# A change to a kernel

A Trainium2 kernel in raw Bass. Each change is traced through the code before it is run; then its result is given, and at the end why.

## The inputs

From the reference program:

~~~python
D_MODEL = 1024
BATCH = 1
SEQ = 256
DEPTH = 2
DEC_BATCH = 1
DEC_SEQ = 32
PAST_LEN = 256
CHUNK = 64
Q_BLOCK = 128
N_A_LAYERS = DEPTH // 2
N_B_LAYERS = DEPTH - N_A_LAYERS
MLA_HEADS = 12
QK_NOPE_DIM = 64
QK_ROPE_DIM = 32
V_HEAD_DIM = 64
Q_LORA = 384
KV_LORA = 256
ROPE_BASE = 10000.0
DIFF_HEADS = 6
DIFF_DIM = 64
MEM_LEN = 256
MEM_HEADS = 4
MEM_DIM = 64
MEM_WIDTH = MEM_HEADS * MEM_DIM
MAIN_WIDTH = MLA_HEADS * V_HEAD_DIM
MIX_WIDTH = MAIN_WIDTH + MEM_WIDTH
A_IN = Q_LORA + KV_LORA + QK_ROPE_DIM + MEM_WIDTH
B_Q = DIFF_HEADS * 2 * DIFF_DIM
B_IN = B_Q + MEM_WIDTH
B_V = DIFF_HEADS * 2 * DIFF_DIM
NUM_BUCKETS = 32
MAX_DISTANCE = 128
N_EXPERTS = 16
N_GROUPS = 4
EXPERTS_PER_GROUP = N_EXPERTS // N_GROUPS
TOP_K = 2
D_EXPERT = 512
DN_ALPHA = (2 * DEPTH) ** 0.25
DN_BETA = (8 * DEPTH) ** -0.25
EPS = 1e-6
kernel_name = 'yoco_mla_diffattn_grouped_moe_stream_step'
~~~

The reference program's inputs, by name, type and shape:

~~~text
x_prompt: float32 [1, 256, 1024]
x_sample: float32 [1, 32, 1024]
cache_mla_ckv: float32 [1, 1, 256, 256]
cache_mla_kpe: float32 [1, 1, 256, 32]
cache_diff_k: float32 [1, 256, 6, 2, 64]
cache_diff_v: float32 [1, 256, 6, 128]
cache_mem_k: float32 [2, 1, 256, 4, 64]
cache_mem_v: float32 [2, 1, 256, 4, 64]
mem_prompt: float32 [1, 256, 1024]
w_in_a: float32 [1, 1024, 928]
q_norm_g: float32 [1, 384]
kv_norm_g: float32 [1, 256]
w_uq: float32 [1, 384, 1152]
w_ukv: float32 [1, 256, 1536]
w_in_b: float32 [1, 1024, 1024]
w_kv_shared: float32 [1024, 1536]
lambda_q1: float32 [1, 64]
lambda_k1: float32 [1, 64]
lambda_q2: float32 [1, 64]
lambda_k2: float32 [1, 64]
diff_norm_g: float32 [1, 128]
rel_bias: float32 [32, 6]
w_mem_kv: float32 [2, 1024, 512]
w_out: float32 [2, 1024, 1024]
ln1_g: float32 [2, 1024]
ln1_b: float32 [2, 1024]
ln2_g: float32 [2, 1024]
ln2_b: float32 [2, 1024]
router_w: float32 [1024, 16]
router_bias: float32 [16]
expert_w_gate: float32 [2, 16, 1024, 512]
expert_w_up: float32 [2, 16, 1024, 512]
expert_w_down: float32 [2, 16, 512, 1024]
~~~

## The kernel

This version passes the check below. Parts that the changes do not touch are left out, as marked.

~~~python
import math
from contextlib import ExitStack
import numpy as np
import concourse.bass as bass
from concourse import mybir
F32 = mybir.dt.float32
I32 = mybir.dt.int32
BF16 = mybir.dt.bfloat16
U32 = mybir.dt.uint32
ALU = mybir.AluOpType
ACT = mybir.ActivationFunctionType
AX = mybir.AxisListType
D = 1024
SEQ, DEC, PAST, MEM = 256, 32, 256, 256
NT = SEQ + DEC
NK = SEQ + PAST + DEC
DEPTH = 2
CHUNK = 64
P = 128
KC = D // P
AH, NOPE, ROPE, VD = 12, 64, 32, 64
QKD = NOPE + ROPE
QL, KVL = 384, 256
BH, BD = 6, 64
BQ = BH * 2 * BD
MH, MD = 4, 64
MW = MH * MD
MAIN = AH * VD
A_IN = QL + KVL + ROPE + MW
NE, NG, EPG, FE = 16, 4, 4, 512
CAP = 64
PASSES = -(-NT // CAP)
PACK = 2 * NT
XGW = PACK + CAP
ROWS = NE * CAP
ALPHA = (2 * DEPTH) ** 0.25
EPS = 1e-6
MASKED = -1e30
LAM_INIT = 0.8 - 0.6 * math.exp(-0.3 * 1)
TOKS = [(0, P), (P, P), (2 * P, DEC)]
KEYS = [(0, P), (P, P), (2 * P, P), (3 * P, P), (4 * P, DEC)]
SAMPLE_KEY = SEQ
NSK = PAST + DEC
BIAS_D0 = SEQ + DEC - 1
BIAS_W = BIAS_D0 + P
BIAS_ROWS = P + 2
CONST = {}
# ... lines 48 to 52 left out
CONST_W = _at
def shape_constants():
    c = np.zeros((P, CONST_W), np.float32)
    def put(name, rows, value):
        a, n = CONST[name]
        c[rows, a:a + n] = value
# ... lines 59 to 86 left out
def encoder_step(nc, ins, outs):
    ctx = ExitStack()
    with ctx:
        def sem(name):
            return ctx.enter_context(nc.semaphore(name))
        ARENA = 52900
        arena = ctx.enter_context(nc.sbuf_tensor("arena", [P, ARENA], F32))
        class Region:
            def __init__(self, start, end=ARENA):
                self.at, self.end = start, end
            def cut(self, *dims):
                n = int(np.prod(dims))
                v = arena[:, self.at:self.at + n]
                self.at += n
                assert self.at <= self.end, (self.at, self.end)
                if len(dims) == 2:
                    v = v.rearrange("p (a b) -> p a b", a=dims[0])
                elif len(dims) == 3:
                    v = v.rearrange("p (a b c) -> p a b c", a=dims[0], b=dims[1])
                return v
        SLOT = 4096
# ... lines 108 to 111 left out
        const = base.cut(CONST_W)
# ... lines 113 to 119 left out
        lam_s = base.cut(8)
# ... lines 121 to 127 left out
        row_inv = base.cut(3, 4)
        gates = base.cut(2, 3)
        flag = ctx.enter_context(nc.sbuf_tensor("flag", [1, 1], I32))
        starts = ctx.enter_context(nc.sbuf_tensor("starts", [1, PASSES * NE], I32))
        out_row = ctx.enter_context(nc.sbuf_tensor("out_row", [P, 2 * 3], U32))
        def cst(name, rows=slice(0, P)):
            a, n = CONST[name]
            return const[rows, a:a + n]
        ident, ones, tri = cst("ident"), cst("ones"), cst("tri")
        Z = base.at
        za = Region(Z)
        mix = za.cut(3, D)
# ... lines 140 to 167 left out
        kd_feat = zb.cut(BH, NK)
        qd_feat = zb.cut(BH, NT)
        qm1_feat = zb.cut(2, NT)
        bias_p = zb.cut(BH, 384)
        bias_s = zb.cut(3, NSK)
        prob1 = zb.cut(2, 2, 384)
# ... lines 174 to 221 left out
        bank = [ctx.enter_context(nc.psum_tensor(f"bank{i}", [P, 512], F32)) for i in range(8)]
        bias_dram = nc.dram_tensor("bias_rows", (BH, BIAS_ROWS, BIAS_W), F32, kind="Internal").ap()
        y_dram = nc.dram_tensor("expert_rows", (PASSES * ROWS, D), F32, kind="Internal").ap()
# ... lines 225 to 237 left out
        act_own = sem("act_own"); dve_own = sem("dve_own"); pool_own = sem("pool_own")
# ... lines 239 to 244 left out
        o_ready = sem("o_ready"); o_copied = sem("o_copied")
# ... lines 246 to 266 left out
        OV = ("ov_w", "ov_pk", "ov_xg", "ov_gu", "ov_sig", "ov_h", "ov_ht", "ov_htc", "ov_y", "ov_yc", "ov_st", "ov_dve")
# ... lines 268 to 284 left out
        def emptied(n):
            return evac[order[n]], order[:n + 1].count(order[n])
        def ring_bank(n):
            return bank[RING0 + n % RING]
        def mine(name, who):
            a = job0[name]
            s = dict(stages)[name]
            return [(k, a + k) for k in range(len(s)) if s[k] == who]
        def job_end(name):
            return job0[name] + len(dict(stages)[name])
        steps = [[("mp", h) for h in range(MH)] + [("ms", 0)]
                 + [s for g in range(3) for s in [("ap", 4 * g + k) for k in range(4)] + [("as", g)]],
                 [("mp", h) for h in range(MH)] + [("ms", 0)] + [("dp", h) for h in range(BH)]
                 + [("ds", g) for g in range(3)]]
        SEGS = {"mp": [(0, 256), (256, 512)], "ap": [(0, 128), (128, 384)], "dp": [(0, 128), (128, 384)]}
        BLOCKS = {"mp": [(0, 0, 0), (0, 1, 128), (1, 0, 256), (1, 1, 384)],
                  "ap": [(0, 0, 0), (1, 0, 128), (1, 1, 256)], "dp": [(0, 0, 0), (1, 0, 128), (1, 1, 256)]}
        NS = [len(s) for s in steps]
        def s_bank(n, m=0):
            return bank[((0, 1, 4), (5, 6, 7))[m][n % 3]]
        T_LAG, O_LAG = 2, 3
# ... lines 306 to 317 left out
        def wait_if(eng, s, value):
            if not isinstance(value, int) or value > 0:
                eng.wait_ge(s, value)
        class Own:
            def __init__(self, eng, own):
                self.eng, self.own, self.n, self.last = eng, own, {}, None
            def __call__(self, ins, s=None):
                s = self.own if s is None else s
                self.n[s.name] = self.n.get(s.name, 0) + 1
                ins.then_inc(s, 1)
                self.last = (s, self.n[s.name])
            def settle(self):
                self.eng.wait_ge(*self.last)
        @block.sync
        def _(sp):
            def load_mem(l):
                sp.dma_start(w_mem[l], ins["w_mem_kv"][l].rearrange("(p k) f -> p k f", k=KC)).then_inc(w_in[f"mem{l}"], 16)
            def store_mem(l, k, v):
                for o, src in (("k", k), ("v", v)):
                    sp.dma_start(outs[f"new_mem_{o}_prompt"][l, 0].rearrange("(t p) h d -> p t (h d)", p=P), src).then_inc(out_mem, 16)
# ... lines 338 to 354 left out
            def half_loads(name, src, after):
                sp.wait_ge(proj_ready, job_end(after))
                v = src.rearrange("(p k) f -> p k f", k=KC)
                for i in range(2):
                    sp.dma_start(w_out[i], v[:, 4 * i:4 * i + 4, :]).then_inc(w_in[name], 16)
            def load_up(l, e, buffer, s):
                for u, name in enumerate(("expert_w_gate", "expert_w_up")):
                    src = ins[name][l][bass.ds(e, 1)].rearrange("o (p k) f -> (o p) k f", k=KC)
                    sp.dma_start(buffer[:, u], src).then_inc(s, 16)
            def load_down(l, e, j, s):
                src = ins["expert_w_down"][l].rearrange("e (h p c) n -> e p h c n", h=2, c=2)
                for h in range(2):
                    sp.dma_start(dn[j][:, h], src[bass.ds(e, 1), :, h].rearrange("o p c n -> (o p) c n")).then_inc(s, 16)
            def experts(l, before_gu0, before_down, before_gu1):
# ... lines 369 to 372 left out
                load_down(l, 1, 1, dn_in[1])
                sp.wait_ge(o_ready, sum(NS[:l + 1]))
                load_up(l, 1, gu_one, one_in)
                sp.wait_ge(proj_ready, job_end(before_gu1))
                load_up(l, 2, gu[1], gu_in[1])
                def following(i, last=False):
                    sp.wait_ge(gu_ready[0 if isinstance(i, int) and i == 1 else 1], i + 8 * l)
                    load_up(l, 2 * i + 1, gu[0], gu_in[0])
                    sp.wait_ge(y_ready[0], i + 8 * l)
                    load_down(l, 2 * i, 0, dn_in[0])
                    if not last:
                        sp.wait_ge(gu_ready[0], i + 8 * l + 1)
                        load_up(l, 2 * i + 2, gu[1], gu_in[1])
                    sp.wait_ge(y_ready[1], i + 8 * l)
                    load_down(l, 2 * i + 1, 1, dn_in[1])
# ... lines 388 to 407 left out
            def load_kvs(c):
                kvs = ins["w_kv_shared"].rearrange("(p k) f -> p k f", k=KC)
                sp.dma_start(w_kvs[c], kvs[:, :, 512 * c:512 * (c + 1)]).then_inc(w_in["kvs"], 16)
# ... lines 411 to 431 left out
            def skewed(first_query, heads, rows, cols):
                a = BIAS_D0 - first_query
                v = flat[heads, a:a + P * (BIAS_W - 1)].rearrange("h (q w) -> q h w", w=BIAS_W - 1)
                return v[0:rows, :, 0:cols]
            sp.dma_start(bias_p[:, :, 0:P], skewed(0, slice(0, BH), P, P)).then_inc(bias_p_in, 16)
            sp.dma_start(bias_p[:, :, P:3 * P], skewed(P, slice(0, BH), P, 2 * P)).then_inc(bias_p_in, 16)
            for j in range(4):
                sp.dma_start(bias_s[32 * j:32 * j + 32], skewed(SEQ, slice(j // 2, BH, 2), DEC, NSK)).then_inc(bias_p_in, 16)
# ... lines 440 to 446 left out
            experts(1, "qd", "kvs", "outs1")
            for t, (a, n) in enumerate(TOKS):
                sp.wait_ge(ln_done, 9 + t + 1)
                dst = outs["y_prompt"][0, a:a + n] if t < 2 else outs["y_sample"][0]
# ... lines 451 to 456 left out
        def _(pe):
            mm, tr = nc.tensor.matmul, nc.tensor.transpose
            job = [0]
            def fill(name=None):
                n = job[0]
                if name:
                    assert job0[name] == n, (name, n, job0[name])
                if n >= RING:
                    pe.wait_ge(*emptied(n - RING))
                job[0] += 1
                return ring_bank(n)
            def to_features(name, src, ready, before):
                for t in range(3):
                    if ready is not None:
                        pe.wait_ge(ready, before + t + 1)
                    tile_to_features(name if t == 0 else None, src, t)
            def tile_to_features(name, src, t):
                n = TOKS[t][1]
                per = 4 if t < 2 else 8
                for k0 in range(0, KC, per):
                    b = fill(name if k0 == 0 else None)
                    for k in range(per):
                        last = tr(b[:, k * n:(k + 1) * n], src[0:n, t, k0 + k::KC], ident[0:n, 0:n])
                    last.then_inc(proj_ready, 1)
            def attention(l):
                s0 = sum(NS[:l])
                def scores(n):
                    kind, h = steps[l][n]
                    if n >= 3:
                        pe.wait_ge(exp_done, s0 + n - 2)
                    b = s_bank(n)
                    if kind in ("mp", "ms"):
                        q, kt = (qm_feat, mem_kt) if l == 0 else (qm1_feat, mem_kt1)
                    if kind == "mp":
                        r = slice(64 * (h % 2), 64 * (h % 2) + 64)
                        for qt in range(2):
                            last = mm(b[:, 256 * qt:256 * qt + 256], q[r, h // 2, P * qt:P * qt + P],
                                      kt[r, 0, h // 2, :], start=True, stop=True)
                    elif kind == "ms":
                        for j in range(4):
                            r = slice(64 * (j % 2), 64 * (j % 2) + 64)
                            last = mm(b[32 * j:32 * j + 32, 0:MEM], q[r, j // 2, SEQ:NT], kt[r, 1, j // 2, :],
                                      start=True, stop=True, tile_position=(64 * (j % 2), 32 * j))
                    elif kind == "ap":
                        g, hh = (h // 4) % 2, h % 4
                        for qt in range(2):
                            a, z = SEGS[kind][qt]
                            last = mm(b[:, a:z], q_feat[0:QKD, hh, P * qt:P * qt + P],
                                      k_feat[0:QKD, g, hh, 0:z - a], start=True, stop=True)
                    elif kind == "as":
                        for j in range(4):
                            last = mm(b[32 * j:32 * j + 32, 0:NSK], q_feat[0:QKD, j, SEQ:NT],
                                      k_feat[0:QKD, h % 2, j, SAMPLE_KEY:NK], start=True, stop=True,
                                      tile_position=(0, 32 * j))
                    elif kind == "dp":
                        for m in range(2):
                            b = s_bank(n, m)
                            for qt in range(2):
                                a, z = SEGS[kind][qt]
                                last = mm(b[:, a:z], qd_feat[64 * m:64 * m + 64, h, P * qt:P * qt + P],
                                          kd_feat[64 * m:64 * m + 64, h, 0:z - a], start=True, stop=True)
                    elif kind == "ds":
                        for j in range(4):
                            m, hd = j % 2, 2 * h + j // 2
                            last = mm(b[32 * j:32 * j + 32, 0:NSK], qd_feat[64 * m:64 * m + 64, hd, SEQ:NT],
                                      kd_feat[64 * m:64 * m + 64, hd, SAMPLE_KEY:NK], start=True, stop=True,
                                      tile_position=(64 * m, 32 * j))
                    last.then_inc(scores_ready, 1)
                def turn(n):
                    kind, h = steps[l][n]
                    pe.wait_ge(probs_ready, s0 + n + 1)
                    if s0 + n >= 1:
                        pe.wait_ge(pt_copied, s0 + n)
                    p = prob[:, n % 2, :] if l == 0 else prob1[:, n % 2].rearrange("p a b -> p (a b)")
                    b = bank[2]
                    if kind in BLOCKS:
                        for i, (qt, kt, c) in enumerate(BLOCKS[kind]):
                            last = tr(b[:, P * i:P * i + P], p[:, c:c + P], ident)
                    else:
                        nk = MEM if kind == "ms" else NSK
                        for c in range(0, nk, P):
                            w = min(P, nk - c)
                            last = tr(b[0:w, c:c + P], p[:, c:c + w], ident)
                    last.then_inc(pt_ready, 1)
                def values(n):
                    kind, h = steps[l][n]
                    pe.wait_ge(pt_copied, s0 + n + 1)
                    if s0 + n >= 1:
                        pe.wait_ge(o_copied, s0 + n)
                    pt = (prob_t if l == 0 else prob1_t)[:, n % 2, :]
                    mv, smv = (mem_v, smem_v) if l == 0 else (mem_v1, smem_v1)
                    b = bank[3]
                    w = {"mp": MD, "ap": VD, "dp": 2 * BD}.get(kind)
                    if kind in BLOCKS:
                        v = mv if kind == "mp" else v_all
                        for qt in range(2):
                            mine_ = [(i, kt) for i, (q, kt, c) in enumerate(BLOCKS[kind]) if q == qt]
                            for i, kt in mine_:
                                last = mm(b[:, qt * w:(qt + 1) * w], pt[:, P * i:P * i + P], v[:, kt, h * w:(h + 1) * w],
                                          start=(i, kt) == mine_[0], stop=(i, kt) == mine_[-1])
                    elif kind == "ds":
                        for m in range(2):
                            for c in range(3):
# ... lines 560 to 565 left out
                    else:
                        nk, v, c0, h0 = (MEM, smv, 0, 0) if kind == "ms" else (NSK, v_all, 2, 4 * h)
                        nc_ = -(-nk // P)
                        for c in range(nc_):
                            for j in range(4):
                                k = min(P, nk - c * P)
                                last = mm(b[DEC * j:DEC * (j + 1), 0:64], pt[0:k, P * c + 32 * j:P * c + 32 * j + 32],
                                          v[0:k, c0 + c, (h0 + j) * 64:(h0 + j + 1) * 64],
                                          start=c == 0, stop=c == nc_ - 1, tile_position=(0, DEC * j))
                    last.then_inc(o_ready, 1)
                for n in range(NS[l] + O_LAG):
                    if l == 0 and n < NS[0] and n >= 5 and (n - 5) % 5 == 0:
# ... lines 578 to 588 left out
            def keys_queries(g):
# ... lines 590 to 601 left out
                for hh in range(4):
# ... lines 603 to 610 left out
                    mm(b[NOPE:QKD, 0:NT], cst("rot", slice(NOPE, QKD)), q_feat[NOPE:QKD, hh, :], start=True, stop=True,
                       tile_position=(64, 64)).then_inc(proj_ready, 1)
            def project_out(l):
                pe.wait_ge(w_in[f"out{l}"], 32)
# ... lines 615 to 634 left out
                def logits(t):
                    a, n = TOKS[t]
                    for k in range(KC):
                        last = mm(bank[0][0:n, NE * t:NE * (t + 1)], x_feat[:, k, a:a + n], router_w[:, k, :],
                                  start=k == 0, stop=k == KC - 1)
                    return last
# ... lines 641 to 664 left out
            def expert_pack(j, at):
                for k in range(KC):
                    for t, (a, n) in enumerate(TOKS):
                        for s in range(3):
                            last = mm(bank[5 + j][:, CAP * k:CAP * (k + 1)], x_part[0:n, s, t, k::KC],
                                      pick[0:n, t, bass.ds(at, CAP)], start=(t, s) == (0, 0), stop=(t, s) == (2, 2))
                return last
            def expert_up(j, w):
                for k in range(KC):
                    for half in range(2):
                        last = mm(bank[j][64 * half:64 * half + 64, :].rearrange("p (u f) -> p u f", u=2),
                                  xg[:, j, k, :], w[:, :, k, 256 * half:256 * half + 256],
                                  start=k == 0, stop=k == KC - 1, tile_position=(0, 64 * half))
                return last
            def expert_turn(j):
                for c in range(2):
                    last = tr(bank[2][:, P * c:P * c + P], hid[:, j, c::2], ident)
                return last
            def expert_down(j):
                for half in range(2):
                    for c in range(2):
                        for n in range(2):
                            last = mm(bank[3 + j][64 * n:64 * n + 64, :], hid_t[:, j, c, 64 * half:64 * half + 64],
                                          dn[j][:, half, c, 512 * n:512 * n + 512],
                                      start=(half, c) == (0, 0), stop=(half, c) == (1, 1), tile_position=(0, 64 * n))
                return last
            def experts(l):
                def pack(i, j):
                    at = pe.value_load(starts[0:1, bass.ds(2 * i + j, 1)], min_val=0, max_val=PACK)
                    expert_pack(j, at).then_inc(packed[j], 1)
                def up(i, j):
                    start = isinstance(i, int) and i == 0
                    if start and j:
                        w = gu_one
                        pe.wait_ge(one_in, 32 * l + 32)
                    elif start or j:
                        w = gu[0]
                        pe.wait_ge(gu_in[0], 32 * i + 256 * l + 32)
                    else:
                        w = gu[1]
                        pe.wait_ge(gu_in[1], 32 * i + 224 * l)
                    pe.wait_ge(xg_ready[j], i + 8 * l + 1)
                    expert_up(j, w).then_inc(gu_ready[j], 1)
                def down(i, j):
                    at = i + 8 * l
                    pe.wait_ge(h_ready[j], at + 1)
                    expert_turn(j).then_inc(ht_ready[j], 1)
                    pe.wait_ge(ht_copied[j], at + 1)
                    pe.wait_ge(dn_in[j], 32 * i + 256 * l + 32)
                    wait_if(pe, y_copied[j], at)
                    expert_down(j).then_inc(y_ready[j], 1)
                def pair(i, last=False):
                    up(i, 1)
                    if not last:
                        pack(i + 1, 0)
                    down(i, 0)
                    if not last:
                        up(i + 1, 0)
                        pack(i + 1, 1)
                    down(i, 1)
                pe.wait_ge(pick_ready, l + 1)
                pe.wait_ge(rest_ready, 6 * l + 6)
                expert_pack(0, 0).then_inc(packed[0], 1)
                up(0, 0)
                pe.wait_ge(starts_ready, l + 1)
                pack(0, 1)
                pair(0)
                with pe.Fori(1, NE // 2 - 1) as i:
                    pair(i)
                pair(NE // 2 - 1, last=True)
                more = pe.value_load(flag[0:1, 0:1], min_val=0, max_val=1)
                with pe.If(more > 0):
                    o = ov[l]
# ... lines 738 to 749 left out
            def memory_features(name, src):
                for t in range(2):
                    for k0 in (0, 4):
                        b = fill(name if (t, k0) == (0, 0) else None)
                        for k in range(4):
                            last = tr(b[:, P * k:P * k + P], src[:, t, k0 + k::KC], ident)
                        last.then_inc(proj_ready, 1)
            def memory_kv(name, feat, w):
                for t in range(2):
                    b = fill(name if t == 0 else None)
                    for k in range(KC):
                        last = mm(b[:, :], feat[:, k, P * t:P * t + P], w[:, k, :], start=k == 0, stop=k == KC - 1)
                    last.then_inc(proj_ready, 1)
# ... lines 763 to 766 left out
            b = fill("bias")
            mm(b[0:BH, 0:BIAS_W], rel_tab[0:32, :], onehot[0:32, :], start=True, stop=True).then_inc(proj_ready, 1)
            pe.wait_ge(x_in, 32)
            to_features("x0", x_tok, None, 0)
# ... lines 771 to 823 left out
            mm(b[NOPE:QKD, 0:DEC], ckv_new[0:DEC, 2, KVL:KVL + ROPE], ident[0:DEC, 0:DEC], start=True, stop=True,
               tile_position=(0, 64)).then_inc(proj_ready, 1)
            pe.wait_ge(w_in["ukv"], 16)
            pe.wait_ge(*emptied(job0["ckvt"] + 2))
# ... lines 828 to 903 left out
        def _(ac):
            own = Own(ac, act_own)
            f = nc.scalar.activation
            def jobs(name):
                for k, n in mine(name, "a"):
                    ac.wait_ge(proj_ready, n + 1)
                    yield k, ring_bank(n)
            def out_of(ins):
                own(ins, evac["a"])
            ac.dma_start(mem_in, ins["mem_prompt"][0].rearrange("(t p) d -> p t d", p=P)).then_inc(mem_in_s, 16)
            ac.dma_start(ident, ins["constants"][:, 0:P]).then_inc(ident_in, 16)
            ac.dma_start(rel_tab[0:32, :], ins["rel_bias"]).then_inc(bias_in, 16)
            ac.dma_start(onehot[0:32, :], ins["bucket_onehot"]).then_inc(bias_in, 16)
            ac.dma_start(const[:, P:], ins["constants"][:, P:]).then_inc(const_in, 16)
            ac.dma_start(smem_k0, ins["cache_mem_k"][0, 0].rearrange("(t p) h d -> p t (h d)", p=P)).then_inc(smem_in, 16)
            ac.dma_start(smem_v, ins["cache_mem_v"][0, 0].rearrange("(t p) h d -> p t (h d)", p=P)).then_inc(smem_in, 16)
# ... lines 920 to 927 left out
            def copies(name, dst):
                for k, b in jobs(name):
                    d, s = dst(k, b)
                    out_of(nc.scalar.copy(d, s))
            def feat_dst(k, b):
                if k == 4:
                    return (x_feat[:, :, SEQ:NT], b[:, 0:KC * DEC].rearrange("p (k n) -> p k n", n=DEC))
                t, k0 = k // 2, 4 * (k % 2)
                return x_feat[:, k0:k0 + 4, P * t:P * t + P], b[:, :].rearrange("p (k n) -> p k n", n=P)
            def mem_dst(feat):
                return lambda k, b: (feat[:, 4 * (k % 2):4 * (k % 2) + 4, P * (k // 2):P * (k // 2) + P],
                                     b[:, :].rearrange("p (k n) -> p k n", n=P))
# ... lines 940 to 964 left out
            def attention(l):
                s0 = sum(NS[:l])
                def exps(n):
                    kind, h = steps[l][n]
                    b = s_bank(n)
                    ac.wait_ge(stats_ready, s0 + n + 1)
                    p = prob[:, n % 2, :] if l == 0 else prob1[:, n % 2].rearrange("p a b -> p (a b)")
                    if s0 + n >= 2:
                        ac.wait_ge(pt_ready, s0 + n - 1)
                    if kind in ("mp", "ap"):
                        for i, (a, z) in enumerate(SEGS[kind]):
                            last = f(p[:, a:z], b[:, a:z], ACT.Exp, bias=neg_max[:, n % 3, i:i + 1],
                                     accum_out=row_sum[:, n % 3, i:i + 1])
                            if i == 0:
                                own(last)
                    elif kind == "dp":
                        for m in range(2):
                            for i, (a, z) in enumerate(SEGS[kind]):
                                c = 2 * i + m
                                last = f(prob1[:, n % 2, m, a:z], prob1[:, n % 2, m, a:z], ACT.Exp,
                                         bias=neg_max[:, n % 3, c:c + 1], accum_out=row_sum[:, n % 3, c:c + 1])
                                if (m, i) != (1, 1):
                                    own(last)
                    else:
                        nk = MEM if kind == "ms" else NSK
                        src = p[:, 0:nk] if kind == "ds" else b[:, 0:nk]
                        last = f(p[:, 0:nk], src, ACT.Exp, bias=neg_max[:, n % 3, 0:1],
                                 accum_out=row_sum[:, n % 3, 0:1])
                    own(last, exp_done)
                def turned(n):
                    kind, h = steps[l][n]
                    ac.wait_ge(pt_ready, s0 + n + 1)
                    pt = (prob_t if l == 0 else prob1_t)[:, n % 2, :]
                    w = {"mp": 512, "ap": 384, "dp": 384}.get(kind, 2 * P)
                    last = nc.scalar.copy(pt[:, 0:w], bank[2][:, 0:w])
                    if kind in ("as", "ds"):
                        own(last)
                        last = nc.scalar.copy(pt[0:DEC, 2 * P:3 * P], bank[2][0:DEC, 2 * P:3 * P])
                    own(last, pt_copied)
                def squares(n):
                    kind, h = steps[l][n]
                    ac.wait_ge(o_copied, s0 + n + 1)
                    for rows, t, hd in ([(P, 0, h), (P, 1, h)] if kind == "dp" else [(DEC, 2, 2 * h), (DEC, 2, 2 * h + 1)]):
                        own.settle()
                        own(f(sq_tmp[0:rows, :], mix[0:rows, t, P * hd:P * hd + P], ACT.Square,
                              accum_out=head_ss[0:rows, t, hd:hd + 1]))
                for n in range(NS[l] + O_LAG):
                    if l == 0 and n < NS[0] and n >= 5 and (n - 5) % 5 == 0:
                        keys_queries((n - 5) // 5)
                    if n < NS[l]:
                        exps(n)
                    if 0 <= n - T_LAG < NS[l]:
                        turned(n - T_LAG)
                    if n >= O_LAG and steps[l][n - O_LAG][0] in ("dp", "ds"):
                        squares(n - O_LAG)
            def keys_queries(g):
                for k, b in jobs(f"kq{g}"):
                    hh = (k - 4) // 2
                    if k < 4:
                        own(nc.scalar.copy(k_feat[0:NOPE, g % 2, k, 0:NK // 2], b[0:NOPE, 0:NK // 2]))
                        out_of(nc.scalar.copy(k_feat[0:NOPE, g % 2, k + 1, 0:NK // 2], b[NOPE:P, 0:NK // 2]))
                    else:
                        out_of(nc.scalar.mul(q_feat[0:QKD, hh, :], b[0:QKD, 0:NT], QKD ** -0.5))
            def normalise(n, t):
                ac.wait_ge(var_ready, 3 * n + t + 1)
                own(f(rstd[:, t, :], mean_var[:, t, 1:2], ACT.Sqrt, bias=eps_col, scale=1.0), var_root)
                ac.wait_ge(scale_ready, 3 * n + t + 1)
                own(f(x_tok[:, t, :], x_tok[:, t, :], ACT.Identity, bias=shift[:, t, :], scale=rstd[:, t, :]), normed)
            def act_expert(j):
                return f(act[:, j, :], bank[j][:, 0:256], ACT.Exp, scale=-1.0)
            def fill_xg(j):
                return nc.scalar.copy(xg[:, j].rearrange("p k n -> p (k n)"), bank[5 + j][:, :])
            def experts(l):
                def take(i, j):
                    ac.wait_ge(packed[j], i + 8 * l + 1)
                    fill_xg(j).then_inc(xg_ready[j], 1)
                def gate(i, j):
                    ac.wait_ge(gu_ready[j], i + 8 * l + 1)
                    act_expert(j).then_inc(sig_ready[j], 1)
                def store(i, j):
                    at = i + 8 * l
                    wait_if(ac, y_stored[j], 32 * i + 256 * l)
                    ac.wait_ge(y_ready[j], at + 1)
                    nc.scalar.copy(y_out[:, j, :], bank[3 + j][:, :]).then_inc(y_copied[j], 1)
                    ac.wait_ge(y_copied[j], at + 1)
                    for n in range(2):
                        ac.dma_start(y_dram[bass.ds(2 * CAP * i + CAP * j, CAP), 512 * n:512 * n + 512],
                                     y_out[64 * n:64 * n + 64, j, :]).then_inc(y_stored[j], 16)
                def pair(i, last=False):
                    gate(i, 1)
                    if not last:
                        take(i + 1, 0)
                    store(i, 0)
                    if not last:
                        gate(i + 1, 0)
                        take(i + 1, 1)
                    store(i, 1)
# ... lines 1062 to 1070 left out
                with ac.If(more > 0):
# ... lines 1072 to 1074 left out
                    with ac.Fori(0, NE) as e:
                        with ac.Fori(0, PASSES - 1) as q:
# ... lines 1077 to 1081 left out
                            ac.wait_ge(o["ov_y"], n + 1)
                            nc.scalar.copy(y_out[:, 0, :], bank[3][:, :]).then_inc(o["ov_yc"], 1)
                            ac.wait_ge(o["ov_yc"], n + 1)
                            for c in range(2):
# ... lines 1086 to 1090 left out
                def round_part(part, t, src, s, n):
                    ac.wait_ge(s, 6 * l + n)
                    own(nc.scalar.copy(x_part[:, part, t, :], src), part_ready)
# ... lines 1094 to 1122 left out
            def kvs_dst(k, b):
                t, c = k // 3, k % 3
                n = TOKS[t][1]
                kt = (0, 1, 4)[t]
                return {0: [(k_new[0:n, t, 0:512], b[0:n, :])],
                        1: [(k_new[0:n, t, 512:BQ], b[0:n, 0:256]), (v_all[0:n, kt, 0:256], b[0:n, 256:512])],
                        2: [(v_all[0:n, kt, 256:BQ], b[0:n, :])]}[c]
# ... lines 1130 to 1148 left out
        def _(ve):
            own = Own(ve, dve_own)
            V = nc.vector
            tt, ts, stt, red = V.tensor_tensor, V.tensor_scalar, V.scalar_tensor_tensor, V.tensor_reduce
            def step(ins, s=None):
                own(ins, s)
                own.settle()
            def jobs(name):
                for k, n in mine(name, "v"):
                    ve.wait_ge(proj_ready, n + 1)
                    yield k, ring_bank(n)
            def out_of(ins):
                own(ins, evac["v"])
            def copies(name, dst):
                for k, b in jobs(name):
                    d, s = dst(k, b)
                    out_of(V.tensor_copy(d, s))
            def feat_dst(k, b):
                if k == 4:
                    return (x_feat[:, :, SEQ:NT], b[:, 0:KC * DEC].rearrange("p (k n) -> p k n", n=DEC))
                t, k0 = k // 2, 4 * (k % 2)
                return x_feat[:, k0:k0 + 4, P * t:P * t + P], b[:, :].rearrange("p (k n) -> p k n", n=P)
# ... lines 1171 to 1173 left out
            def mem_dst(feat):
                return lambda k, b: (feat[:, 4 * (k % 2):4 * (k % 2) + 4, P * (k // 2):P * (k // 2) + P],
                                     b[:, :].rearrange("p (k n) -> p k n", n=P))
# ... lines 1177 to 1209 left out
            def ckvt_dst(k, b):
                if k < 2:
                    return ckv_feat[:, k, 0:512], b[:, :]
                return ckv_feat[:, :, 512:NK], b[:, 0:2 * DEC].rearrange("p (c n) -> p c n", c=2)
# ... lines 1214 to 1223 left out
            ve.wait_ge(lam_exp, 1)
            step(tt(lam_s[:, 4:5], lam_s[:, 2:3], lam_s[:, 3:4], ALU.subtract))
            step(ts(lam_s[:, 5:6], lam_s[:, 4:5], LAM_INIT, -1.0, ALU.add, ALU.mult))
            for m in (32, 96):
                own(V.tensor_copy(map_coef[m:m + 32, :], lam_s[m:m + 32, 5:6]))
            def keys_queries(g):
                for k, b in jobs(f"kq{g}"):
                    hh = (k - 4) // 2
                    if k < 4:
                        own(V.tensor_copy(k_feat[0:NOPE, g % 2, k - 1, NK // 2:NK], b[0:NOPE, 0:NK // 2]))
                        out_of(V.tensor_copy(k_feat[0:NOPE, g % 2, k, NK // 2:NK], b[NOPE:P, 0:NK // 2]))
                    else:
                        r = slice(NOPE, QKD)
                        own(tt(rope_tmp[r, :], b[r, 0:NT], cst("sinq", r), ALU.mult), evac["v"])
                        step(tt(q_feat[r, hh, :], q_feat[r, hh, :], cst("cosq", r), ALU.mult))
                        step(tt(q_feat[r, hh, :], q_feat[r, hh, :], rope_tmp[r, :], ALU.add), q_ready)
            def attention(l):
                s0 = sum(NS[:l])
                def stats(n):
                    kind, h = steps[l][n]
                    ve.wait_ge(scores_ready, s0 + n + 1)
                    b = s_bank(n)
                    nm = neg_max[:, n % 3, :]
                    if kind == "ap":
                        step(V.memset(b[0:CHUNK, :].rearrange("p (q k) -> p q k", q=2)[:, :, CHUNK:P], MASKED))
                    if kind in ("ap", "mp"):
                        for i, (a, z) in enumerate(SEGS[kind]):
                            own(red(nm[:, i:i + 1], b[:, a:z], AX.X, ALU.max, negate=True),
                                stats_ready if i else None)
                    elif kind == "dp":
                        if s0 + n >= 2:
                            ve.wait_ge(pt_ready, s0 + n - 1)
                        for m in range(2):
                            step(tt(prob1[:, n % 2, m, :], s_bank(n, m)[:, 0:384], bias_p[:, h, :], ALU.add))
                        for i, (a, z) in enumerate(SEGS[kind]):
                            own(red(nm[:, 2 * i:2 * i + 2], prob1[:, n % 2, :, a:z], AX.X, ALU.max, negate=True),
                                stats_ready if i else None)
                    elif kind == "ds":
                        if s0 + n >= 2:
                            ve.wait_ge(pt_ready, s0 + n - 1)
                        p = prob1[:, n % 2].rearrange("p a b -> p (a b)")[:, 0:NSK]
                        step(tt(p, b[:, 0:NSK], bias_s[:, h, :], ALU.add))
                        own(red(nm[:, 0:1], p, AX.X, ALU.max, negate=True), stats_ready)
                    else:
                        nk = MEM if kind == "ms" else NSK
                        own(red(nm[:, 0:1], b[:, 0:nk], AX.X, ALU.max, negate=True), stats_ready)
                def post(n):
                    kind, h = steps[l][n]
                    own.settle()
                    ve.wait_ge(exp_done, s0 + n + 1)
                    rs, ri = row_sum[:, n % 3, :], row_inv[:, n % 3, :]
                    if kind in ("mp", "ap"):
                        own(V.reciprocal(ri[:, 0:2], rs[:, 0:2]), probs_ready)
                        return
                    p = prob[:, n % 2, :] if l == 0 else prob1[:, n % 2].rearrange("p a b -> p (a b)")
                    if kind == "dp":
                        step(V.reciprocal(ri[:, 0:4], rs[:, 0:4]))
                        for i in range(2):
                            step(ts(ri[:, 2 * i + 1:2 * i + 2], ri[:, 2 * i + 1:2 * i + 2], lam_s[:, 5:6], None, ALU.mult))
                        for i, (a, z) in enumerate(SEGS[kind]):
                            own(ts(prob1[:, n % 2, 0, a:z], prob1[:, n % 2, 0, a:z], ri[:, 2 * i:2 * i + 1], None, ALU.mult))
                        own.settle()
                        for i, (a, z) in enumerate(SEGS[kind]):
                            own(stt(prob1[:, n % 2, 0, a:z], prob1[:, n % 2, 1, a:z], ri[:, 2 * i + 1:2 * i + 2],
                                    prob1[:, n % 2, 0, a:z], ALU.mult, ALU.add), probs_ready if i else None)
                        return
                    nk = MEM if kind == "ms" else NSK
                    step(V.reciprocal(ri[:, 0:1], rs[:, 0:1]))
                    if kind == "ds":
                        step(tt(ri[:, 0:1], ri[:, 0:1], map_coef, ALU.mult))
                    own(ts(p[:, 0:nk], p[:, 0:nk], ri[:, 0:1], None, ALU.mult), probs_ready)
                def outputs(n):
                    kind, h = steps[l][n]
                    ve.wait_ge(o_ready, s0 + n + 1)
                    b = bank[3]
                    if kind in ("mp", "ap"):
                        c = (MAIN if kind == "mp" else 0) + 64 * h
                        own(tt(mix[:, 0:2, c:c + 64], b[:, 0:P].rearrange("p (q d) -> p q d", q=2),
                               row_inv[:, n % 3, 0:2].unsqueeze(2).broadcast_to([P, 2, 64]), ALU.mult), o_copied)
                    elif kind == "dp":
                        own(V.tensor_copy(mix[:, 0:2, P * h:P * h + P], b[:, 0:2 * P].rearrange("p (q d) -> p q d", q=2)),
                            o_copied)
                    elif kind == "ds":
                        for j in range(2):
                            own(V.tensor_copy(mix[0:DEC, 2, 256 * h + P * j:256 * h + P * (j + 1)],
                                              b[DEC * j:DEC * (j + 1), 0:P]), o_copied if j else None)
                    else:
                        c = MAIN if kind == "ms" else 256 * h
                        for j in range(4):
                            own(V.tensor_copy(mix[0:DEC, 2, c + 64 * j:c + 64 * (j + 1)], b[DEC * j:DEC * (j + 1), 0:64]),
                                o_copied if j == 3 else None)
                if l == 0:
                    ve.wait_ge(out_mem, 32)
                for n in range(NS[l] + O_LAG):
                    if l == 0 and n < NS[0] and n >= 5 and (n - 5) % 5 == 0:
                        if n == 5:
                            ve.wait_ge(kpe_spread, 1)
# ... lines 1321 to 1327 left out
            def ln_stats(n, t):
                for c in range(2):
                    own(V.bn_stats(bn[:, t, 6 * c:6 * c + 6], x_tok[:, t, 512 * c:512 * c + 512]))
                own.settle()
                own(V.bn_aggr(mean_var[:, t, :], bn[:, t, :]), var_ready)
            def ln_scale(n, t):
                ve.wait_ge(var_root, 3 * n + t + 1)
                step(V.reciprocal(rstd[:, t, :], rstd[:, t, :]))
                step(stt(shift[:, t, :], mean_var[:, t, 0:1], -1.0, rstd[:, t, :], ALU.mult, ALU.mult), scale_ready)
            def ln_finish(n, t):
                ve.wait_ge(ln_in, 32 * (n + 1))
                ve.wait_ge(normed, 3 * n + t + 1)
                x = x_tok[:, t, :]
                step(tt(x, x, ln_par[:, 0, :], ALU.mult))
                step(tt(x, x, ln_par[:, 1, :], ALU.add), ln_done)
# ... lines 1343 to 1349 left out
                def ranks(src, n, g, e, out):
                    v = src.rearrange("p (g e) -> p g e", e=4)
                    other, self_ = (v.unsqueeze(2).broadcast_to([P, n, 4, 4]), v.unsqueeze(3).broadcast_to([P, n, 4, 4]))
                    g4, e4 = (z.rearrange("p (g i j) -> p g i j", i=4, j=4) for z in (g, e))
                    own(tt(g4, other, self_, ALU.is_gt))
                    step(tt(e4, other, self_, ALU.is_equal))
                    t4 = cst("tri4").unsqueeze(1).broadcast_to([P, n, 16])
                    step(tt(e.rearrange("p (g k) -> p g k", k=16), e.rearrange("p (g k) -> p g k", k=16), t4, ALU.mult))
                    step(tt(g, g, e, ALU.add))
                    step(red(out.rearrange("p (g i) -> p g i", i=4), g4, AX.X, ALU.add))
# ... lines 1360 to 1369 left out
                def chosen(src, s, out):
                    step(tt(picked, src, sel[:, s, :], ALU.mult))
                    step(red(out, picked.rearrange("p (t e) -> p t e", e=NE), AX.X, ALU.add))
# ... lines 1373 to 1406 left out
            def hidden(j, s, n, signal):
                ts(act[:, j, :], act[:, j, :], 1.0, None, ALU.add).then_inc(s, 1)
                ve.wait_ge(s, n + 1)
                V.reciprocal(act[:, j, :], act[:, j, :]).then_inc(s, 1)
                ve.wait_ge(s, n + 2)
                tt(act[:, j, :], act[:, j, :], bank[j][:, 0:256], ALU.mult).then_inc(s, 1)
                ve.wait_ge(s, n + 3)
                tt(hid[:, j, :], act[:, j, :], bank[j][:, 256:512], ALU.mult).then_inc(signal, 1)
            def hidden_t(j, signal):
                V.tensor_copy(hid_t[:, j].rearrange("p c n -> p (c n)"), bank[2][:, 0:256]).then_inc(signal, 1)
            def experts(l):
                def form(i, j):
                    ve.wait_ge(sig_ready[j], i + 8 * l + 1)
                    hidden(j, dve_moe, 6 * i + 3 * j + 48 * l, h_ready[j])
                def turned(i, j):
                    ve.wait_ge(ht_ready[j], i + 8 * l + 1)
                    hidden_t(j, ht_copied[j])
                def pair(i, last=False):
                    turned(i, 0)
                    form(i, 1)
                    turned(i, 1)
                    if not last:
                        form(i + 1, 0)
# ... lines 1430 to 1478 left out
                def combine(t):
                    n = TOKS[t][1]
                    ve.wait_ge(back_in[t], 32 * (l + 1))
                    for s in range(2):
                        step(stt(x_tok[0:n, t, :], back[0:n, s, t, :], gates[0:n, s, t:t + 1], x_tok[0:n, t, :],
                                 ALU.mult, ALU.add))
                    ln_stats(2 * l + 1, t)
                    ln_scale(2 * l + 1, t)
# ... lines 1487 to 1540 left out
        def _(po):
            own = Own(po, pool_own)
            G = nc.gpsimd
# ... lines 1544 to 1557 left out
            def ln_load(g, b, l):
                for i, name in enumerate((g, b)):
                    po.dma_start(ln_par[:, i, :], ins[name][l].partition_broadcast(P)).then_inc(ln_in, 16)
            def layer(l):
                po.wait_ge(o_ready, sum(NS[:l + 1]))
                if l == 1:
                    po.wait_ge(out_dk, 64)
# ... lines 1565 to 1580 left out
                def bring_back(rows):
                    for t, (a, n) in enumerate(TOKS):
                        for s in range(2):
                            c = 3 * s + t
                            po.indirect_dma_start(back[0:n, s, t, :], None, y_dram[0:rows, :],
                                                  bass.IndirectOffsetOnAxis(out_row[0:n, c:c + 1], axis=0)).then_inc(back_in[t], 16)
# ... lines 1587 to 1593 left out
_INS = ["x_prompt", "x_sample", "cache_mla_ckv", "cache_mla_kpe", "cache_diff_k", "cache_diff_v", "cache_mem_k",
# ... lines 1595 to 1597 left out
_OUTS = [("y_prompt", (1, SEQ, D)), ("y_sample", (1, DEC, D)),
# ... lines 1599 to 1603 left out
def kernel(**inputs):
# ... lines 1605 to 1609 left out
    arrays.update(constants=constants, bucket_onehot=onehot)
    arrays = {f"in_{name}": a for name, a in arrays.items()}
    ins = {name[3:]: nc.dram_tensor(name, a.shape, mybir.dt.from_np(a.dtype), kind="ExternalInput").ap()
           for name, a in arrays.items()}
    outs = {name: nc.dram_tensor(f"out_{name}", shape, F32, kind="ExternalOutput").ap() for name, shape in _OUTS}
# ... lines 1615 to 1618 left out
~~~

## The check

Each version is built for the chip and then run in the instruction-level simulator with its race detector on. The run must end, and the outputs must be finite and agree with the reference within bounds. A version can fail by a data race, a semaphore race, a deadlock, NaN or inf, wrong values, a read of memory that it has not written, or a refusal by the build. The simulator fills memory that was never written with NaN and refuses most reads of bytes that still belong to an earlier tile.

## Change 1, to the kernel above

~~~diff
--- before.py
+++ after.py
@@ -478,6 +478,10 @@
                     for k in range(per):
                         last = tr(b[:, k * n:(k + 1) * n], src[0:n, t, k0 + k::KC], ident[0:n, 0:n])
                     last.then_inc(proj_ready, 1)
+            def keep_warm(b, columns):
+                for c in range(0, columns, 512):
+                    n = min(512, columns - c)
+                    mm(b[:, 0:n], ident, const[:, 0:n], start=True, stop=True)
             def attention(l):
                 s0 = sum(NS[:l])
                 def scores(n):
@@ -509,12 +513,12 @@
                                       k_feat[0:QKD, h % 2, j, SAMPLE_KEY:NK], start=True, stop=True,
                                       tile_position=(0, 32 * j))
                     elif kind == "dp":
-                        for m in range(2):
-                            b = s_bank(n, m)
-                            for qt in range(2):
-                                a, z = SEGS[kind][qt]
-                                last = mm(b[:, a:z], qd_feat[64 * m:64 * m + 64, h, P * qt:P * qt + P],
-                                          kd_feat[64 * m:64 * m + 64, h, 0:z - a], start=True, stop=True)
+                        for qt in range(2):
+                            a, z = SEGS[kind][qt]
+                            for m in range(2):
+                                last = mm(s_bank(n, m)[:, a:z], qd_feat[64 * m:64 * m + 64, h, P * qt:P * qt + P],
+                                          kd_feat[64 * m:64 * m + 64, h, 0:z - a], start=True, stop=True,
+                                          tile_position=(64 * m, 0))
                     elif kind == "ds":
                         for j in range(4):
                             m, hd = j % 2, 2 * h + j // 2
@@ -524,6 +528,10 @@
                     last.then_inc(scores_ready, 1)
                 def turn(n):
                     kind, h = steps[l][n]
+                    if l == 0:
+                        if n >= 1:
+                            pe.wait_ge(pt_copied, n)
+                        keep_warm(bank[2], 128)
                     pe.wait_ge(probs_ready, s0 + n + 1)
                     if s0 + n >= 1:
                         pe.wait_ge(pt_copied, s0 + n)
@@ -722,6 +730,7 @@
                         up(i + 1, 0)
                         pack(i + 1, 1)
                     down(i, 1)
+                keep_warm(bank[1], 2560)
                 pe.wait_ge(pick_ready, l + 1)
                 pe.wait_ge(rest_ready, 6 * l + 6)
                 expert_pack(0, 0).then_inc(packed[0], 1)
@@ -1003,6 +1012,11 @@
                     own(last, pt_copied)
                 def squares(n):
                     kind, h = steps[l][n]
+                    if kind == "dp":
+                        ac.wait_ge(o_ready, s0 + n + 1)
+                        for t in range(2):
+                            own(nc.scalar.mul(mix[:, t, P * h:P * h + P], bank[3][:, P * t:P * t + P],
+                                              row_inv[:, n % 3, 2 * t:2 * t + 1]), o_copied if t else None)
                     ac.wait_ge(o_copied, s0 + n + 1)
                     for rows, t, hd in ([(P, 0, h), (P, 1, h)] if kind == "dp" else [(DEC, 2, 2 * h), (DEC, 2, 2 * h + 1)]):
                         own.settle()
@@ -1254,7 +1268,8 @@
                         if s0 + n >= 2:
                             ve.wait_ge(pt_ready, s0 + n - 1)
                         for m in range(2):
-                            step(tt(prob1[:, n % 2, m, :], s_bank(n, m)[:, 0:384], bias_p[:, h, :], ALU.add))
+                            own(tt(prob1[:, n % 2, m, :], s_bank(n, m)[:, 0:384], bias_p[:, h, :], ALU.add))
+                        own.settle()
                         for i, (a, z) in enumerate(SEGS[kind]):
                             own(red(nm[:, 2 * i:2 * i + 2], prob1[:, n % 2, :, a:z], AX.X, ALU.max, negate=True),
                                 stats_ready if i else None)
@@ -1277,12 +1292,10 @@
                         return
                     p = prob[:, n % 2, :] if l == 0 else prob1[:, n % 2].rearrange("p a b -> p (a b)")
                     if kind == "dp":
+                        if n >= 8:
+                            ve.wait_ge(o_copied, s0 + n - 2)
                         step(V.reciprocal(ri[:, 0:4], rs[:, 0:4]))
-                        for i in range(2):
-                            step(ts(ri[:, 2 * i + 1:2 * i + 2], ri[:, 2 * i + 1:2 * i + 2], lam_s[:, 5:6], None, ALU.mult))
-                        for i, (a, z) in enumerate(SEGS[kind]):
-                            own(ts(prob1[:, n % 2, 0, a:z], prob1[:, n % 2, 0, a:z], ri[:, 2 * i:2 * i + 1], None, ALU.mult))
-                        own.settle()
+                        step(stt(ri[:, 1:4:2], ri[:, 1:4:2], lam_s[:, 5:6], rs[:, 0:4:2], ALU.mult, ALU.mult))
                         for i, (a, z) in enumerate(SEGS[kind]):
                             own(stt(prob1[:, n % 2, 0, a:z], prob1[:, n % 2, 1, a:z], ri[:, 2 * i + 1:2 * i + 2],
                                     prob1[:, n % 2, 0, a:z], ALU.mult, ALU.add), probs_ready if i else None)
@@ -1294,15 +1307,14 @@
                     own(ts(p[:, 0:nk], p[:, 0:nk], ri[:, 0:1], None, ALU.mult), probs_ready)
                 def outputs(n):
                     kind, h = steps[l][n]
+                    if kind == "dp":
+                        return
                     ve.wait_ge(o_ready, s0 + n + 1)
                     b = bank[3]
                     if kind in ("mp", "ap"):
                         c = (MAIN if kind == "mp" else 0) + 64 * h
                         own(tt(mix[:, 0:2, c:c + 64], b[:, 0:P].rearrange("p (q d) -> p q d", q=2),
                                row_inv[:, n % 3, 0:2].unsqueeze(2).broadcast_to([P, 2, 64]), ALU.mult), o_copied)
-                    elif kind == "dp":
-                        own(V.tensor_copy(mix[:, 0:2, P * h:P * h + P], b[:, 0:2 * P].rearrange("p (q d) -> p q d", q=2)),
-                            o_copied)
                     elif kind == "ds":
                         for j in range(2):
                             own(V.tensor_copy(mix[0:DEC, 2, 256 * h + P * j:256 * h + P * (j + 1)],
~~~

### Trace

1. Hunks in order.
   - `keep_warm(b, columns)`: a new PE helper, fp32 matmuls of `ident` with `const[:, 0:n]`.
   - `scores`, "dp": loops swapped to qt outer, m inner, with `tile_position=(64 * m, 0)`; banks {0,1,4} and {5,6,7}.
   - `turn`: at l == 0, a wait on `pt_copied` for n and `keep_warm(bank[2], 128)`.
   - PE `experts`: `keep_warm(bank[1], 2560)` before `pick_ready`.
   - ACT `squares`, "dp": waits on `o_ready`, scales `bank[3]` by `row_inv` into `mix`, increments `o_copied`.
   - DVE `stats`, "dp": one settle after two adds.
   - DVE `post`, "dp": a wait on `o_copied`, a folded coefficient, normalisation of map 0 dropped.
   - DVE `outputs`: "dp" returns at once, and its copy is removed.

2. Does `keep_warm` read written bytes? `c = np.zeros((P, CONST_W), np.float32)` fills all rows. ACT loads `ident` and `const[:, P:]` into the same const tensor. The width exceeds 512, since ident (128) and the NT-wide `sinq` and `cosq` (288 each) already sum to 704. The wait on `const_in` is in unseen lines, but these matmuls come late, after "rot" is used for the queries or around it. Operands are SBUF, output is 512 fp32 in one bank: legal.

3. `bank[2]` at l = 0. For n = 0 nothing printed reads it. For n = 1, `pt_copied >= 1` means ACT finished `turned(0)`; for n = 19, `pt_copied >= 19` means `turned(18)` is done. The transposes that follow are on the same queue, and matmuls complete in program order (the Trainium skill's tensor engine page). No reader is live.

4. `bank[1]` before the experts. NS[0] = 4+1+15 = 20 and NS[1] = 4+1+6+3 = 14. The last steps, 19 and 13, both have n % 3 == 1, so both used `bank[1]`. Their DVE and ACT reads precede `probs_ready`, which the last `turn` awaits. The printed `logits` uses `bank[0]`. Lines 641 to 664 and part of `project_out` are unseen, so whether routing reads `bank[1]` there stays open and carries no verdict.

5. "dp" scores. Row tile 0 writes only `s_bank(n, 0)` and row tile 64 only `s_bank(n, 1)`: for n = 5, banks 4 and 7. The PSUM page warns of two row tiles in one bank; here they have separate banks. Operands start at partition 64m, which matches the tile position. `last` is still m = 1, qt = 1. This closes.

6. Algebra in `post`. Columns are c = 2i + m. `reciprocal` gives ri = 1/rs. The new `stt` sets ri[1], ri[3] to ri·lam·rs[0], rs[2], with matching shapes [P,2]. Then p0 + p1·ri[2i+1] is formed, and the ACT multiplies by `row_inv[:, n % 3, 2 * t:2 * t + 1]`, i.e. 1/rs[2t]. The product equals the old p0/rs0 − lam·p1/rs1. Each dependent `step` settles. In `stats`, the settle on the second add covers the first on the in-order DVE queue.

7. The ACT multiply. A [P,1] scale and a PSUM input are legal for the engine, which takes per-partition scales. `ac.wait_ge(o_ready, s0 + n + 1)` orders it after the values matmuls; `values(n+1)` waits for `o_copied`, so `bank[3]` is not overwritten early.

8. Two engines now increment `o_copied`. Is that a semaphore race? `values(n)` waits for s0+n before it signals `o_ready`, and each increment for step n follows that signal, so increments are in one order. `Own.last` on ACT then holds a small count (1 to 6), yet the explicit wait for s0+n+1 stands before the settle. DVE's count for step 11 is 26 where the true value is 32; a settle right after that output would be weak, but printed lines show no dependence on one there.

9. Who still reads `row_inv` late? Before, DVE alone read and wrote it. Now ACT reads slot n % 3 in `squares(n)`, at ACT iteration n+3, after `exps(n+3)` and `turned(n+1)`. The slot's next writer is `post(n+3)`. For dp writers 8, 9 and 10, `ve.wait_ge(o_copied, s0 + n - 2)` at n = 8 asks for s0+6, which is step 5 complete. Steps 5, 6, 7 overwrite slots of steps 2, 3, 4, read by DVE itself. Closed for dp.

10. Steps 11, 12, 13 are "ds". They miss that branch and run `step(V.reciprocal(ri[:, 0:1], rs[:, 0:1]))`, then the `map_coef` multiply, on slots 2, 0, 1: the slots of dp steps 8, 9, 10. ACT's t = 0 multiply reads exactly column 0. Does another wait order them?
    - `post(11)` waits `exp_done` s0+12, from `exps(11)`. ACT's loop puts `squares(8)` after `exps(11)`, so this gives nothing.
    - `post(10)` waited for `o_copied` s0+8, which is step 7 only.
    - `outputs(8)` now returns without a wait; its old place on the DVE queue gave the order.

11. Could `stats` cover it? `stats(13)` waits for `turn(11)`, which needs `probs_ready` of step 11, so `post(11)` precedes it. The strongest earlier wait is `stats(12)`: `pt_ready` s0+11, which is `turn(10)`, needing `pt_copied` s0+10 from `turned(9)`. ACT runs `turned(9)` just before `squares(8)`. Only if `values(9)` came before `turn(10)` on PE would step 8 be covered; that loop body is unseen.

12. The last trip, `post(13)` against `squares(10)`. `exps(13)` precedes `squares(10)` on ACT. `stats(13)` gives `turn(11)`, and even a `values(10)` ahead of it waits only for `o_copied` s0+10, step 9. Only `outputs(11)` placed ahead of `post(13)` in the unseen DVE loop would help, since `values(11)` needs s0+11. With the usual order of stats, post, outputs, nothing orders slot 1.

13. Deadlock check: `post(8)` needs `squares(5)`, which needs `values(5)` and `exps(8)`; those need `stats(8)` and `post(7)` at most. No cycle.

14. Weighing: arithmetic, banks and semaphore counts hold. The standing fault is `row_inv`: ds `post` rewrites column 0 of a slot that ACT may still be reading as the dp scale, with the guard placed only in the dp branch. The forecast is a data race on `row_inv`, with the unseen loop order as the remaining doubt.

Verdict before the run: it fails with a data race (chance of passing: 24 in 100).

### Result

The version failed with a data race.

~~~text
RaceCondition: Single-core race (core 0)
WRITE(arena) without proper synchronization with prior op READ(arena) which is Activation instruction #311, but this WRITE is only synchronized with Activation instructions through #310.
Prior Instruction I-4576 : ACT Activation wait:S[o_ready]>=29 out=[dt.float32@arena_set+32983:[[52900, 128], [1, 128]]] in=[dt.float32@bank3_set:[[512, 128], [1, 128]], 0, dt.float32@arena_set+32589:[[52900, 128], [1, 1]], 0] func=ActivationFunctionType.Identity  update:S[act_own]++1
Current Instruction I-5835 : DVE Reciprocal wait:S[exp_done]>=32 out=[dt.float32@arena_set+32589:[[52900, 128], [1, 1]]] in=[dt.float32@arena_set+32577:[[52900, 128], [1, 1]]]  update:S[dve_own]++1
~~~

## Trying a fix

Step 10 found this fault. `o_ready` >= 29 marks `squares(8)` with t = 0, reading `row_inv` slot 2 column 0 at 32589; `exp_done` >= 32 marks `post(11)`, whose "ds" reciprocal writes that word. The `o_copied` guard must cover both kinds.

~~~diff
--- before.py
+++ after.py
@@ -1292,7 +1292,7 @@
                         return
                     p = prob[:, n % 2, :] if l == 0 else prob1[:, n % 2].rearrange("p a b -> p (a b)")
+                    if kind in ("dp", "ds") and n >= 8:
+                        ve.wait_ge(o_copied, s0 + n - 2)
                     if kind == "dp":
-                        if n >= 8:
-                            ve.wait_ge(o_copied, s0 + n - 2)
                         step(V.reciprocal(ri[:, 0:4], rs[:, 0:4]))
                         step(stt(ri[:, 1:4:2], ri[:, 1:4:2], lam_s[:, 5:6], rs[:, 0:4:2], ALU.mult, ALU.mult))
~~~

Steps 11, 12 and 13 now wait for `o_copied` 29, 30 and 31, so the scaling of steps 8, 9 and 10 is complete before each slot is rewritten. `squares(n - 3)` needs nothing from `post(n)`, so no cycle appears, and `values` keeps the increments of the two engines in one order. The risk is a later fault that this race hid, such as the short `o_copied` count in the DVE settle, or readers of `mix` in left-out lines. A pass is likely. Chance of passing: 84 in 100.

The patched version passed the check.

The pass confirms that the wait on `o_copied` orders the ACT scaling before the "ds" reciprocal; the patched version was not run on a chip. It cures the fault: at n = 11, 12 and 13 the wait asks for exactly the step that last read the slot. The rest of the change stays. For those three steps, the rest of `post(n)` can no longer overlap the two scalings in `squares(n - 3)`; the `ACT.Square` instructions after them are not waited for. The pass does not prove each of the three waits by itself. Another place would be just before the `reciprocal` of `ri[:, 0:1]`, for "ds" only.

## Why change 1 failed

The rule is the Trainium skill's, on its overview page: engines run in parallel and are ordered only by semaphores. `exp_done` comes from `exps(n)`, which ACT runs before `squares(n - 3)`, so it says nothing of that later read.

In the first kernel the same reciprocal was safe because the `row_inv` of a dp step was read only by DVE, inside `post`, and each `post` begins with `own.settle()`. A chip could be harmed, since ACT could scale head 3 (step 8) by the ds reciprocal; not run.

The trace in hindsight. Steps 9 and 10 decided it: the slot's ACT reader, then the "ds" writer outside the guard.

One clause in step 10 does not hold: "its old place on the DVE queue gave the order". The removed dp branch of `outputs` was a `tensor_copy` that never read `row_inv`; there was no cross-engine reader to order.

Step 2 also places the warm matmuls too late. `T_LAG` is 2 and the first `keys_queries` call comes at n = 5 of the loop, so ACT takes the transposes of `turn(0)` before the query jobs that use "rot". This did no harm: `keep_warm(bank[2], 128)` reads only `const[:, 0:128]`, which is `ident`, and so needs nothing from the load of `const[:, P:]`.

Steps 11 and 12 rested on the unseen PE and DVE loop order. The first result settles that this order does not cover step 8. The pair of step 12, `post(13)` against `squares(10)`, was not reported, so no run shows whether it raced. The patched version's pass settles, for the simulator, step 4's doubt on `bank[1]` and step 8's on the weak settle.

To carry over. When a change moves the last read of a rotating buffer to another engine, list every later writer of that slot, including those of other step kinds, and check that each is ordered after the new reader, by a wait of its own or through a chain of waits and queue order. A signal that the reader's engine gives before the read is not enough.
